# A change to a kernel

A Trainium2 kernel in raw Bass. Each change is traced through the code before it is run; then its result is given, and at the end why.

## The inputs

From the reference program:

~~~python
D_MODEL = 1024
BATCH = 1
SEQ = 256
DEPTH = 2
GRID_W = 64
D_MIX = D_MODEL
GROUP_W = D_MIX // 4
HEAD_DIM = 64
CONV_A_WIDTH = 31
GQA_HEADS = GROUP_W // HEAD_DIM
GQA_KV_HEADS = 2
CHUNK = 128
SGU_GROUPS = GROUP_W // HEAD_DIM
SGU_GROUP_DIM = GROUP_W // SGU_GROUPS
MLA_HEADS = GROUP_W // HEAD_DIM
MLA_Q_LORA = 3 * D_MODEL // 16
MLA_KV_LORA = D_MODEL // 8
MLA_NOPE = 64
MLA_ROPE = 32
MLA_V = GROUP_W // MLA_HEADS
Q_BLOCK = 128
ROPE_THETA = 10000.0
D_FF = 2816
FFN_CONV_WIDTH = 3
DEEPNORM_ALPHA = (2 * DEPTH) ** 0.25
DEEPNORM_BETA = (8 * DEPTH) ** -0.25
LN_EPS = 1e-5
RMS_EPS = 1e-6
SPLIT_SIZES = (2 * GROUP_W,
               GQA_HEADS * HEAD_DIM,
               GQA_KV_HEADS * HEAD_DIM,
               GQA_KV_HEADS * HEAD_DIM,
               2 * GROUP_W,
               MLA_Q_LORA,
               MLA_KV_LORA,
               MLA_ROPE)
D_IN_PROJ = sum(SPLIT_SIZES)
FFN_RESIDUAL = 0.5
SSD_HEADS = 16
SSD_HEAD_DIM = 64
SSD_GROUPS = 2
BLOCK = 128
def setup_inputs(seed=0):
    out = dict(first_inputs(seed))
    for name, value in second_inputs(seed + 1).items():
        if name != "x":
            out[name + "_2"] = value
    return out
def setup_inputs(seed=0):
    import zlib
    import numpy as np
    out = dict(_drawn_inputs(seed))
    spreads = {}
    factors = {'conv_a_b': 6.826,
     'ln_a_g': 8.0,
     'ln_a_b': 8.0,
     'qk_norm_q': 8.0,
     'qk_norm_k': 8.0,
     'sgu_ln_g': 8.0,
     'sgu_ln_b': 8.0,
     'sgu_b': 8.0,
     'mla_q_norm': 8.0,
     'mla_kv_norm': 8.0,
     'ffn_conv_b': 5.047,
     'mem_norm_2': 7.318,
     'mem_knorm_2': 8.0,
     'ssd_conv_b_2': 3.876,
     'attn_bqkv_2': 4.558,
     'attn_qnorm_2': 7.924,
     'attn_knorm_2': 8.0,
     'attn_sinks_2': 117.503,
     'attn_bo_2': 4.145,
     'xattn_norm_2': 8.0,
     'xattn_qnorm_2': 8.0}
    for name, (base, spread) in spreads.items():
        noise = np.random.default_rng([zlib.crc32(name.encode()), seed]).standard_normal(out[name].shape)
        drawn = base * np.exp(spread * noise) if base else spread * noise
        out[name] = __import__('jax').numpy.asarray(drawn.astype(out[name].dtype))
    for name, factor in factors.items():
        out[name] = (out[name] * factor).astype(out[name].dtype)
    return out
~~~

## The kernel

This version passes the check below. Parts that the changes do not touch are left out, as marked.

~~~python
from contextlib import ExitStack
import numpy as np
import concourse.bass as bass
from concourse import mybir
ALU = mybir.AluOpType
ACT = mybir.ActivationFunctionType
F32 = mybir.dt.float32
F32R = mybir.dt.float32r
AX_X = mybir.AxisListType.X
P = 128
T = 256
TT = T // P
D = 1024
KT = D // P
HALF = 512
# ... lines 16 to 24 left out
TAPS_A = 31
# ... lines 26 to 108 left out
def parameter_rows():
# ... lines 110 to 120 left out
    for g, rows in enumerate(groups):
        at = 0
        for name, n in rows:
            where[name] = (g, at, n)
            at += n
# ... lines 126 to 131 stand in the diff
        out += [(f"{tag}.gate{c}", 1), (f"{tag}.up{c}", 1), (f"{tag}.down{c - 1}", 1)]
    return out + [(f"{tag}.down{NCHUNK - 1}", 1)]
# ... lines 134 to 140 stand in the diff
        units += ffn_units(f"ffn1.{l}")
        if l == 0:
            units += [(f"ssd{j}", 1) for j in range(15)] + [("pool", 1)] + [(f"ssdout{j}", 1) for j in range(8)]
        else:
            units += [(f"qkv{j}", 1) for j in (4, 5, 0, 1, 2, 3)] + [(f"swaout{j}", 1) for j in range(4)]
        units += [(f"xq{l}.{j}", 1) for j in range(4)] + [(f"xo{l}.{j}", 1) for j in range(4)]
        units += ffn_units(f"ffn2.{l}")
    units.append(("spare", 1))
# ... lines 149 to 158 left out
    def next(self, sem, k=1):
        key = id(sem)
        self.value[key] = self.value.get(key, 0) + k
        if self.turn is None:
            return self.value[key]
        assert key in self.per, "a semaphore that the loop doesn't declare"
        return self.turn * self.per[key] + self.value[key]
# ... lines 166 to 177 left out
    def claim(self, bank, name):
        self.fills[bank] += 1
        assert name not in self.of, name
        self.of[name] = (bank, self.fills[bank])
        return self.fills[bank]
def attention_heads(kind, buf, l=0):
    heads = []
    if kind in ("gqa", "swa"):
        for h in range(4 if kind == "gqa" else 16):
            r, kv = 64 * (h % 2), h // (2 if kind == "gqa" else 4)
            q, k, v = buf["q"], buf["k"], buf["v"]
            heads.append(dict(
                q=[[q[r:r + 64, h // 2, P * t:P * t + P]] for t in range(TT)],
                k=[k[r:r + 64, kv, :]],
                v=[[v[:, s, 64 * kv:64 * kv + 64] for s in range(TT)]],
                out=(r, 64), tile=buf["tile"] + h // 2, first=h % 2 == 0, last=h % 2 == 1,
                scale=0.125, slope=2.0 ** (-8.0 * (h + 1) / 16) if kind == "swa" else None, h=h))
    elif kind == "mla":
        for h in range(4):
            q, k, v = buf["q"], buf["k"], buf["v"]
            r = 64 * (h % 2)
            heads.append(dict(
                q=[[q[0:96, h, P * t:P * t + P]] for t in range(TT)],
                k=[k[0:96, h, :]],
                v=[[v[:, s, 64 * h:64 * h + 64] for s in range(TT)]],
                out=(r, 64), tile=buf["tile"] + h // 2, first=h % 2 == 0, last=h % 2 == 1,
                scale=96.0 ** -0.5, slope=None, h=h))
    else:
        for h in range(MEM_HEADS):
            q, k, v = buf["q"], buf["k"], buf["v"]
            heads.append(dict(
                q=[[q[:, 2 * h + c, P * t:P * t + P] for c in range(2)] for t in range(TT)],
                k=[k[:, 2 * h + c, :] for c in range(2)],
                v=[[v[:, s, 256 * h + 128 * c:256 * h + 128 * c + 128] for s in range(TT)] for c in range(2)],
                out=(0, 128), tile=2 * h, first=True, last=True, scale=1.0 / 16, slope=None, h=h))
    for d in heads:
        d["keys"] = [P, T] if kind == "swa" else [T, T]
        d["at"] = [0, d["keys"][0]]
    return heads
def mixed_block_kernel(nc, inp, consts, mem_dram, out, upto=None):
# ... lines 218 to 221 left out
    with ExitStack() as ctx:
# ... lines 223 to 226 left out
        bank = [ctx.enter_context(nc.psum_tensor(f"bank{b}", [P, HALF], F32)) for b in range(8)]
# ... lines 228 to 235 left out
        mix = sb("mix", [P, 2 * KT, T])
# ... lines 237 to 241 left out
        st = sb("st", [P, 64])
        eps = sb("eps", [P, 2])
        bn = sb("bn", [P, TT, 2, 6])
        mv = sb("mv", [P, TT, 2])
        sd = sb("sd", [P, TT])
        rs = sb("rs", [P, 4])
# ... lines 248 to 254 left out
        work = sb("work", [P, WORK])
# ... lines 256 to 274 left out
        prob = carve("att", 2, HALF)
# ... lines 276 to 279 left out
        a_acc = carve("mixer", 2, T)
        g_raw = carve("mixer", 3, T)
        a_sq = g_raw[:, 0:2, :]
        a_sd = g_raw[:, 2, :]
        g_sq = carve("mixer", 3, T)
# ... lines 285 to 289 left out
        c_u = carve("mixer", 2, T)
        c_s = carve("mixer", TT, 256)
        sgu_wt = carve("mixer", 4, P)
        sgu_ln = carve("mixer", 2, 256)
        sgu_b = carve("mixer", 4, P, at=0)
        m_c = carve("mixer", 3, T)
        m_sd = carve("mixer", 2, T)
        m_sq = g_sq
        m_q = carve("mixer", 4, T, at=512)
        m_k = carve("mixer", 4, T, at=1536)
        m_v = carve("mixer", TT, 256, at=2560)
        m_kr = carve("mixer", T)
# ... lines 302 to 337 left out
        def cst(name):
            a, w = cols[name]
            return con[:, a:a + w]
        def par_col(name, i=0):
            g, at, _ = prow[name]
            return par[:, g, at + i:at + i + 1]
# ... lines 344 to 349 left out
        mem_out = sem("mem_out")
        mem_in = sem("mem_in")
        unit_passed = sem("unit_passed")
        bank_full = [sem(f"bank_full{b}") for b in range(8)]
# ... lines 354 to 367 left out
        sd_ready = sem("sd_ready")
        var_ready = sem("var_ready")
        center_ready = sem("center_ready")
        silu_ready = sem("silu_ready")
        conv_ready = sem("conv_ready")
        asq_ready = sem("asq_ready")
        anorm_ready = sem("anorm_ready")
        branch_a = sem("branch_a")
        sq_ready = sem("sq_ready")
# ... lines 377 to 379 left out
        svn_ready = sem("svn_ready")
# ... lines 381 to 383 left out
        sv_ready = sem("sv_ready")
# ... lines 385 to 398 left out
        vec_step = sem("vec_step")
# ... lines 400 to 474 left out
        def _(pe):
            seen = Count()
            mm = pe.matmul
            def claim(b, name):
                n = names.claim(b, name)
                if n >= 2:
                    pe.wait_ge(bank_drained[b], n - 1)
                return bank[b]
            def taken(name):
                b, n = names.of[name]
                pe.wait_ge(bank_drained[b], n)
# ... lines 486 to 522 left out
            def pair_fm(unit, b, name):
                w = weights(unit, (KT, 256))
                dst = claim(b, name)
                first = First()
                for j in range(2):
                    ins = feature_major(dst[:, T * j:T * j + T], w, P * j, P, first)
                ins.then_inc(bank_full[b], 1)
            def pair_tm(unit, b, name):
                w = weights(unit, (KT, 256))
                dst = claim(b, name)
                first = First()
                for tt in range(TT):
                    ins = token_major(dst[:, 256 * tt:256 * tt + 256], w, tt, 0, 256, first)
                ins.then_inc(bank_full[b], 1)
# ... lines 537 to 600 left out
            def mean_squares(tag, sq, h):
                pe.wait_ge(sq_ready, seen.next(sq_ready))
# ... lines 603 to 658 left out
                down(len(unit_names) - 1, NCHUNK - 1, None, last=True)
                seen.next(act_split, NCHUNK)
            def ffn(kind, l):
# ... lines 662 to 668 stand in the diff
                    b = h % 2
                    claim(b, f"{tag}.s{h}")
                    for t in range(TT):
                        at, n = d["at"][t], d["keys"][t]
                        for c in range(len(d["k"])):
                            ins = mm(bank[b][:, at:at + n], d["q"][t][c], d["k"][c][:, 0:n],
                                     start=c == 0, stop=c == len(d["k"]) - 1)
                    ins.then_inc(bank_full[b], 1)
                def transposes(h, d):
# ... lines 678 to 680 left out
                    for s in range(TT):
                        for t in range(TT):
                            if P * s >= d["keys"][t]:
                                continue
                            dst = T * s + P * t - (P if s and d["keys"][0] < T else 0)
# ... lines 686 to 703 left out
                scores(0, heads[0])
                scores(1, heads[1])
                for h in range(len(heads) + 1):
                    if h + 2 < len(heads):
                        scores(h + 2, heads[h + 2])
                    if h < len(heads):
# ... lines 710 to 715 stand in the diff
                pair_fm(f"in{l}.0", 0, f"{t}.a")
                pair_fm(f"in{l}.1", 1, f"{t}.ag")
                pair_fm(f"in{l}.2", 2, f"{t}.q")
                w = weights(f"in{l}.3", (KT, 256))
                claim(3, f"{t}.kv")
                first = First()
                feature_major(bank[3][:, 0:T], w, 0, P, first)
# ... lines 723 to 747 stand in the diff
                claim(5, f"{t}.kdup")
                for v in range(2):
                    ins = mm(bank[5][:, T * v:T * v + T], cst(f"dup{v}"), g_raw[:, 2, :], start=True, stop=True)
                ins.then_inc(bank_full[5], 1)
                claim(7, f"{t}.krot")
                for v in range(2):
                    ins = mm(bank[7][:, T * v:T * v + T], cst(f"rotdup{v}"), g_raw[:, 2, :], start=True, stop=True)
# ... lines 755 to 758 left out
                ukv, sw = w[:, 768:1280], w[:, 1280:1792]
# ... lines 760 to 782 left out
                for tt in range(TT):
                    ins = mm(bank[1][:, 256 * tt:256 * tt + 256], m_c[:, 2, P * tt:P * tt + P],
                             ukv.rearrange("p (h c) -> p h c", h=4)[:, :, 64:128], start=True, stop=True)
                ins.then_inc(bank_full[1], 1)
                rot = cst("mla_rot")[64:96, :]
                for hp in range(2):
                    taken(f"{t}.mq{hp}")
                    claim(2 + hp, f"{t}.mqr{hp}")
                    mm(bank[2 + hp][0:96, :], rot, m_q[64:96, 2 * hp:2 * hp + 2, :], start=True,
# ... lines 792 to 822 stand in the diff
                for j in range(4):
                    pair_tm(f"ssd{j}", j % 2, f"sz{j}")
                for j in range(6):
                    pair_fm(f"ssd{4 + j}", 2 + j % 2, f"sx{j}")
# ... lines 827 to 959 left out
        def _(act):
            seen = Count()
            def step(ins):
                ins.then_inc(act_step, 1)
                act.wait_ge(act_step, seen.next(act_step))
            def full(name):
                b, n = names.of[name]
                act.wait_ge(bank_full[b], n)
                return bank[b]
            def taken(name):
                b, n = names.of[name]
                act.wait_ge(bank_drained[b], n)
            def drained(name, ins):
                ins.then_inc(bank_drained[names.of[name][0]], 1)
            def copy(dst, src):
                return act.activation(dst, src, ACT.Copy)
            split_next = [0]
            def split():
                q = split_next[0]
                split_next[0] += 1
                slot, value, begun, n = split_waits(q)
                act.wait_ge(landed[slot], value)
                if begun is not None:
                    act.wait_ge(unit_passed, begun)
                copy(w_hi[:, q % RING, 0:n], raw[:, slot, 0:n]).then_inc(hi_ready, 1)
# ... lines 985 to 1002 left out
            def start():
# ... lines 1004 to 1019 left out
                for j in range(9):
# ... lines 1021 to 1028 left out
                    if j == 3:
                        for tt in range(TT):
                            act.wait_ge(var_ready, seen.next(var_ready))
                            act.activation(sd[:, tt:tt + 1], mv[:, tt, 1:2], ACT.Sqrt,
                                           bias=eps[:, 0:1]).then_inc(sd_ready, 1)
# ... lines 1034 to 1042 left out
            def squares(raw, h):
                act.activation(x_sq[:, 2 * h:2 * h + 2, :], raw[:, 2 * h:2 * h + 2, :],
                               ACT.Square).then_inc(sq_ready, 1)
            def deviation(tag, h):
                b = full(f"{tag}.ms{h}")
                drained(f"{tag}.ms{h}", act.activation(x_sd[:, h, :], b[:, 0:T], ACT.Sqrt, bias=eps[:, 1:2]))
            def norm(tag, l):
                if tag in ("mix", "ffn"):
                    for tt in range(TT):
                        act.wait_ge(var_ready, seen.next(var_ready))
                        act.activation(sd[:, tt:tt + 1], mv[:, tt, 1:2], ACT.Sqrt,
                                       bias=eps[:, 0:1]).then_inc(sd_ready, 1)
# ... lines 1055 to 1061 left out
            def rms_of_stream(tag, l):
                for tt in range(TT):
                    if (tag, l) == ("ffn1_norm_2", 0):
                        act.wait_ge(var_ready, seen.next(var_ready))
# ... lines 1066 to 1069 left out
                    act.activation(sd[:, tt:tt + 1], st[:, tt:tt + 1], ACT.Sqrt, scale=1.0 / D,
                                   bias=eps[:, 1:2]).then_inc(sd_ready, 1)
# ... lines 1072 to 1075 left out
            def ffn(kind, l):
                tag = f"{kind}.{l}"
                def chunk(c, name, turn):
                    b, n = names.of[name]
                    act.wait_ge(bank_full[b], n if turn is None else turn + n)
                    act.activation(f_silu[:, c % 2, :], bank[b][:, :], ACT.Silu).then_inc(bank_drained[b], 1)
# ... lines 1082 to 1091 left out
            def convffn(l):
                tag = f"conv{l}"
                cw, cb = prow[f"ffn_conv_w{l}a"][0], prow[f"ffn_conv_w{l}b"][0]
                def center(c, name, dst, tile0, turn):
                    b, n = names.of[name]
                    act.wait_ge(bank_full[b], n if turn is None else turn + n)
                    for j in range(2):
                        t = tile0 + 2 * c + j
                        at = bass.ds(44 + t, 1) if turn is None else bass.ds(turn * 4 + 44 + t, 1)
                        ins = act.activation(dst[:, c % 2, j, :], bank[b][:, T * j:T * j + T], ACT.Identity,
                                             scale=par[:, cw, at], bias=par[:, cb, at])
                    ins.then_inc(center_ready, 1)
                def chunk(c, turn):
# ... lines 1105 to 1110 left out
                    act.activation(f_silu[:, c % 2, :], f_gate[:, c % 2, :, :], ACT.Silu).then_inc(silu_ready, 1)
                split()
                split()
                chunk(0, None)
                with act.Fori(0, TURNS, 1) as i:
                    for c in (1, 2):
                        split_in_loop(tag, 3 * c + 1, i)
# ... lines 1118 to 1124 stand in the diff
                        g = sum(e["last"] for e in heads[:h])
                        b = full(f"{tag}.o{g}")
                        if len(d["v"]) == 2:
                            drained(f"{tag}.o{g}", copy(mix[:, d["tile"]:d["tile"] + 2, :], b[:, :]))
                        else:
                            drained(f"{tag}.o{g}", copy(mix[:, d["tile"], :], b[:, 0:T]))
                for h, d in enumerate(heads):
                    act.wait_ge(max_ready, seen.next(max_ready))
                    b = full(f"{tag}.s{h}")
                    for t in range(TT):
                        at, n = d["at"][t], d["keys"][t]
                        src = b if d["slope"] is None else prob[:, h % prob.shape[1], :]
                        ins = act.activation(prob[:, h % prob.shape[1], at:at + n], src[:, at:at + n], ACT.Exp,
                                             scale=d["scale"], bias=nmax[:, h % 2, t:t + 1],
                                             accum_out=expsum[:, h % 2, t:t + 1])
                    if d["slope"] is None:
                        drained(f"{tag}.s{h}", ins)
                    else:
                        act.activation(sinkexp[:, h % 2, :], nmax[:, h % 2, :], ACT.Exp,
                                       bias=w_sink[:, 0, h:h + 1]).then_inc(exp_ready, 1)
                    if h >= 1:
# ... lines 1146 to 1151 stand in the diff
            def turned_probs(h, heads, tag):
                b = full(f"{tag}.p{h}")
                n = sum(heads[h]["keys"])
                drained(f"{tag}.p{h}", copy(prob_t[:, h % 2, 0:n], b[:, 0:n]))
            def mixer(l):
# ... lines 1157 to 1163 left out
                drained(f"{t}.q", copy(g_raw[:, 0:2, :], b[:, :]))
                split()
                b = full(f"{t}.kv")
                copy(g_raw[:, 2, :], b[:, 0:T])
                drained(f"{t}.kv", copy(g_v[:, :, :], b[:, T:2 * T]))
                taken(f"{t}.q")
# ... lines 1170 to 1206 stand in the diff
                for hp in range(2):
                    b = full(f"{t}.mk{hp}")
# ... lines 1209 to 1225 stand in the diff
                for j in range(4):
                    split()
                    b = full(f"sz{j}")
                    drained(f"sz{j}", act.activation(s_z[:, :, 256 * j:256 * j + 256], b[:, :], ACT.Silu))
                for j in range(6):
                    split()
                    b = full(f"sx{j}")
                    for e in range(2):
                        k = 2 * j + e
                        ins = act.activation(s_x[:, k, :], b[:, T * e:T * e + T], ACT.Identity,
                                             scale=par_col("ssd_conv_w_2", 36 + k), bias=par_col("ssd_conv_b_2", k))
# ... lines 1237 to 1258 left out
                for tt in range(TT):
                    for h in range(2):
                        b = full(f"sxt{tt}{h}")
                        drained(f"sxt{tt}{h}", copy(s_xtok[:, tt, HALF * h:HALF * h + HALF], b[:, :]))
                b = full("sbt")
                drained("sbt", copy(s_btok[:, :, :], b[:, 0:2 * P]))
# ... lines 1265 to 1267 left out
                for k in range(4):
                    b = full(f"spo{k}")
                    for j in range(2):
                        ins = act.activation(mix[:, 8 + 2 * k + j, :], b[:, T * j:T * j + T], ACT.Copy,
                                             scale=par_col("pool_scale_2", 2 * k + j))
                    drained(f"spo{k}", ins)
                for g in range(2):
                    b = full(f"sst{g}")
                    drained(f"sst{g}", copy(s_state[:, g, :], b[:, :]))
# ... lines 1277 to 1279 left out
                for g in range(2):
                    for tt in range(TT):
# ... lines 1282 to 1286 left out
                        act.activation(st[:, 16 + i:17 + i], st[:, 8 + i:9 + i], ACT.Sqrt,
                                       scale=1.0 / HALF, bias=eps[:, 1:2]).then_inc(sd_ready, 1)
                for b in (0, 2):
                    full(f"sy.t{b}")
                    for j in range(2):
                        k = 2 * b + j
                        ins = act.activation(mix[:, k, :], bank[b][:, T * j:T * j + T], ACT.Identity,
                                             scale=par_col("ssd_norm_2", k))
                    drained(f"sy.t{b}", ins)
                out_rows(8)
            def activate_xbc(j):
                taken(f"sx{j}")
                act.activation(s_x[:, 2 * j:2 * j + 2, :], s_x[:, 2 * j:2 * j + 2, :], ACT.Silu).then_inc(xbc_ready, 1)
            def swa():
                def projected(j):
# ... lines 1302 to 1308 left out
                    act.activation(w_sq[:, 2 * j:2 * j + 2, :], w_raw[:, 2 * j:2 * j + 2, :],
                                   ACT.Square).then_inc(sq_ready, 1)
# ... lines 1311 to 1351 left out
        def _(dve):
            seen = Count()
            def step(ins):
                ins.then_inc(vec_step, 1)
                dve.wait_ge(vec_step, seen.next(vec_step))
            def full(name):
                b, n = names.of[name]
                dve.wait_ge(bank_full[b], n)
                return bank[b]
            def taken(name):
                b, n = names.of[name]
                dve.wait_ge(bank_drained[b], n)
            def drained(name, ins):
                ins.then_inc(bank_drained[names.of[name][0]], 1)
            def stt(out, in0, scalar, in1, op0, op1):
                return dve.scalar_tensor_tensor(out=out, in0=in0, scalar=scalar, in1=in1, op0=op0, op1=op1)
            def tt_(out, in0, in1, op):
                return dve.tensor_tensor(out=out, in0=in0, in1=in1, op=op)
            def spread(ap, n):
                return ap.unsqueeze(1).broadcast_to([ap.shape[0], n, ap.shape[1]])
# ... lines 1372 to 1377 left out
            def split():
                q = split_next[0]
                split_next[0] += 1
                slot, _, _, n = split_waits(q)
                dve.wait_ge(hi_ready, q + 1)
                tt_(w_lo[:, q % RING, 0:n], raw[:, slot, 0:n], w_hi[:, q % RING, 0:n].bitcast(F32),
                    ALU.subtract).then_inc(unit_split, 1)
# ... lines 1385 to 1544 left out
                def taps(c, name, dst, tile0, turn):
                    dve.wait_ge(center_ready, seen.next(center_ready))
                    b, n = names.of[name]
                    for g, side in ((wa, 0), (wb, 1)):
                        for j in range(2):
                            t = tile0 + 2 * c + j
                            w = par[:, g, bass.ds(t, 1) if turn is None else bass.ds(turn * 4 + t, 1)]
                            part = dst[:, c % 2, j, 1:T] if side == 0 else dst[:, c % 2, j, 0:T - 1]
                            src = bank[b][:, T * j:T * j + T - 1] if side == 0 else bank[b][:, T * j + 1:T * j + T]
                            ins = stt(part, src, w, part, ALU.mult, ALU.add)
                        if side == 0:
                            step(ins)
                    ins.then_inc(bank_drained[b], 1)
# ... lines 1558 to 1578 left out
            def attention(heads, tag, prob=prob, behind={}):
# ... lines 1580 to 1586 left out
                        dve.tensor_scalar(nmax[:, h % 2, :], rmax[:, h % 2, :], -d["scale"], None,
                                          ALU.mult).then_inc(max_ready, 1)
# ... lines 1589 to 1597 left out
                    dve.tensor_scalar(nmax[:, h % 2, :], rmax[:, h % 2, :], -d["scale"], w_sink[:, 1, h:h + 1],
                                      ALU.mult, ALU.min).then_inc(max_ready, 1)
                def finish(h):
# ... lines 1601 to 1609 left out
                    for t in range(TT):
                        part = prob[:, h % prob.shape[1], d["at"][t]:d["at"][t] + d["keys"][t]]
# ... lines 1612 to 1620 left out
            def mixer(l):
# ... lines 1622 to 1626 left out
                drained(f"{t}.a", tt_(a_pad[:, :, PAD_A:PAD_A + T], two(b[:, :]), two(gate_a[:, :]), ALU.mult))
                taken(f"{t}.a")
                g = prow[f"conv_a_w{l}"][0]
                for j in range(2):
# ... lines 1631 to 1637 stand in the diff
                                dve.wait_ge(vec_step, i * 4 + done - 1 + 2 * k + j)
                                stt(a_acc[:, j, :], a_pad[:, j, bass.ds(i * 2 + tap0 + k, T)],
# ... lines 1640 to 1648 stand in the diff
                step(dve.reciprocal(g_sd[:, :, :], g_sd[:, :, :]))
                stt(g_raw[:, 0:2, :], g_raw[:, 0:2, :], par_col("qk_norm_q", l), g_sd[:, 0:2, :], ALU.mult, ALU.mult)
# ... lines 1651 to 1663 stand in the diff
                stt(m_c[0:64, 1, :], m_c[0:64, 1, :], par_col("mla_q_norm", 2 * l + 1)[0:64], m_sd[0:64, 0, :],
# ... lines 1665 to 1676 stand in the diff
                b = full(f"{t}.krot")
                drained(f"{t}.krot", tt_(g_sd[:, 0:2, :], two(b[:, :]), spread(cst("rope_sin"), 2), ALU.mult))
                b = full(f"{t}.kdup")
                drained(f"{t}.kdup", tt_(g_k[:, :, :], two(b[:, :]), spread(cst("rope_cos"), 2), ALU.mult))
                taken(f"{t}.kdup")
                tt_(g_q[:, :, :], g_q[:, :, :], g_t[:, :, :], ALU.add)
                tt_(g_k[:, :, :], g_k[:, :, :], g_sd[:, 0:2, :], ALU.add).then_inc(rot_ready, 1)
                for hp in range(2):
                    b = full(f"{t}.mqr{hp}")
                    drained(f"{t}.mqr{hp}", tt_(two(m_t[64:96, hp, :]), two(b[64:96, :]),
                                                spread(cst("mla_sin")[64:96, :], 2), ALU.mult))
                tt_(m_q[64:96, :, :], m_q[64:96, :, :], spread(cst("mla_cos")[64:96, :], 4), ALU.mult)
                b = full(f"{t}.mkr")
                drained(f"{t}.mkr", tt_(m_sd[64:96, 0, :], b[64:96, 0:T], cst("mla_sin")[64:96, :], ALU.mult))
                step(tt_(m_kr[64:96, :], m_kr[64:96, :], cst("mla_cos")[64:96, :], ALU.mult))
                tt_(m_q[64:96, :, :], m_q[64:96, :, :],
# ... lines 1693 to 1708 stand in the diff
                         [lambda: dve.wait_ge(branch_a, l + 1), all_taken("o0", "o1"), all_taken("c0", "c1"),
                          all_taken("o2", "o3")])
            def ssd():
                for _ in range(5):
                    split()
                for j in range(6):
# ... lines 1715 to 1717 left out
                    for lag in (1, 2, 3):
                        for e in range(2):
                            k = 2 * j + e
                            part = s_x[:, k, lag:T]
# ... lines 1722 to 1730 left out
                drained("sdt", tt_(two(s[0]), two(b[:, 0:32]), spread(s_head[:, 0, :], 2), ALU.add))
# ... lines 1732 to 1780 left out
                def across():
                    for g in range(2):
                        b = full(f"syo{g}")
                        drained(f"syo{g}", tt_(prob[:, g, :].rearrange("p (h c) -> p h c", c=64),
# ... lines 1785 to 1791 left out
                def within(g):
                    for tt in range(TT):
                        b = full(f"syd{g}{tt}")
                        drained(f"syd{g}{tt}", tt_(half(tt, g), b[:, :], half(tt, g), ALU.add))
# ... lines 1796 to 1874 left out
        def _(pool):
            seen = Count()
            def step(ins):
                ins.then_inc(pool_step, 1)
                pool.wait_ge(pool_step, seen.next(pool_step))
            def full(name):
                b, n = names.of[name]
                pool.wait_ge(bank_full[b], n)
# ... lines 1883 to 1937 left out
            def ssd():
# ... lines 1939 to 1944 left out
                for k, w in enumerate(POOL_WINDOWS):
# ... lines 1946 to 1961 left out
                    pool.tensor_tensor(out=mix[:, 8 + 2 * k:10 + 2 * k, :], in0=bufs[0][:, :, POOL_PAD:],
                                       in1=p_u[:, :, POOL_PAD:], op=ALU.subtract).then_inc(pool_ready, 1)
# ... lines 1964 to 1986 left out
        def _(sp):
# ... lines 1988 to 2004 left out
            def columns(name, w, c0, n):
                s = turn_for(name)
                sp.dma_start(slot(name, n), source(w, c0, n)).then_inc(s, 16)
# ... lines 2008 to 2011 left out
            def start():
                sp.dma_start(memx[:, :, :], inp["mem_2"][0].rearrange("(t p) d -> p t d", p=P)).then_inc(memx_in, 16)
                sp.wait_ge(stage_clear, 1)
                for dst, src in stage_loads(True):
                    sp.dma_start(dst, src).then_inc(early_in, 16)
                late, sent = stage_loads(False), 0
                for j in range(8):
# ... lines 2019 to 2022 left out
                    if j >= 2:
                        upto_row = STAGE_DMAS * (j - 1) // 6
                        for dst, src in late[sent:upto_row]:
                            sp.dma_start(dst, src).then_inc(stage_in, 16)
# ... lines 2027 to 2036 stand in the diff
                sp.dma_start(raw[0:64, k, 384:768], inp["mla_w_uq"][l, P:192, :]).then_inc(s, 16)
                sp.dma_start(raw[:, k, 768:1280], inp["mla_w_ukv"][l]).then_inc(s, 16)
                sp.dma_start(raw[:, k, 1280:1792].rearrange("p (g q) -> p g q", g=4),
# ... lines 2040 to 2119 left out
~~~

## The check

Each version is built for the chip and then run in the instruction-level simulator with its race detector on. The run must end, and the outputs must be finite and agree with the reference within bounds. A version can fail by a data race, a semaphore race, a deadlock, NaN or inf, wrong values, a read of memory that it has not written, or a refusal by the build. The simulator fills memory that was never written with NaN and refuses most reads of bytes that still belong to an earlier tile. The race detector takes semaphore waits and drains, with what follows from them, as order. Queue order serves between TensorE's matmuls and transposes, except in the row-tile case below; on another engine it does not order a compute instruction's write after an earlier compute instruction's read, whatever the distance. It also counts as data races, when nothing orders them, two engines on one PSUM bank and 32-partition quadrant, reads included; two matmuls from different row tiles of one tiling mode into one bank and quadrant; and two Pool instructions in which different Q7 cores both read or both write the same 16 partitions, the cores being counted from each operand's start partition. A wait on an engine's compute instruction covers its earlier compute instructions. Most reads of SBUF or PSUM bytes last written under another tensor's name are refused, padding included.

## Change 1, to the kernel above

~~~diff
--- before.py
+++ after.py
@@ -126,6 +126,7 @@
         assert at <= P
     return len(groups), where
 RAW_UNITS = {"mla0": "m0.mv", "mla1": "m1.mv", "pool": "spo3"}
+IN_ORDER = (0, 1, 2, 3, 6, 7, 4, 5)
 def ffn_units(tag):
     out = [(f"{tag}.gate0", 1), (f"{tag}.up0", 1)]
     for c in range(1, NCHUNK):
@@ -134,7 +135,7 @@
 def weight_units():
     units = [(f"mem{j}", 1) for j in range(8)]
     for l in range(2):
-        units += [(f"in{l}.{j}", 1) for j in range(8)] + [(f"mla{l}", 4)]
+        units += [(f"in{l}.{j}", 1) for j in IN_ORDER] + [(f"mla{l}", 4)]
         units += [(f"out{l}.{j}", 1) for j in range(4)]
         units += ffn_units(f"conv{l}")
     for l in range(2):
@@ -662,7 +663,7 @@
                 ffn_any(f"{kind}.{l}", f"{kind}_norm_2{l}")
             def convffn(l):
                 ffn_any(f"conv{l}", f"mix{l}")
-            def attention(heads, tag, prob=prob, normed=()):
+            def attention(heads, tag, prob=prob, normed=(), behind={}):
                 def scores(h, d):
                     if h in normed:
                         pe.wait_ge(norm_ready, seen.next(norm_ready))
@@ -710,6 +711,8 @@
                         transposes(h, heads[h])
                     if h >= 1:
                         values(h - 1, heads[h - 1])
+                    if h in behind:
+                        behind[h]()
             def mixer(l):
                 t = f"m{l}"
                 turned("x0" if l == 0 else "ffn0")
@@ -723,25 +726,25 @@
                 for tt in range(TT):
                     ins = token_major(bank[3][:, T + P * tt:T + P * tt + P], w, tt, P, P, first)
                 ins.then_inc(bank_full[3], 1)
-                pair_fm(f"in{l}.4", 0, f"{t}.u")
-                pair_tm(f"in{l}.5", 1, f"{t}.sv")
                 pair_fm(f"in{l}.6", 2, f"{t}.cq")
+                pe.wait_ge(sq_ready, seen.next(sq_ready))
+                claim(4, f"{t}.qms")
+                mm(bank[4][:, :], cst("mean64"), g_sq[:, 0:2, :], start=True, stop=True).then_inc(bank_full[4], 1)
+                claim(5, f"{t}.kms")
+                mm(bank[5][:, 0:T], cst("mean64"), g_sq[:, 2, :], start=True, stop=True).then_inc(bank_full[5], 1)
                 w = weights(f"in{l}.7", (KT, 160))
                 claim(3, f"{t}.ckv")
                 first = First()
                 feature_major(bank[3][:, 0:T], w, 0, P, first)
                 ins = feature_major(bank[3][0:96, T:2 * T], w, 64, 96, first)
                 ins.then_inc(bank_full[3], 1)
-                pe.wait_ge(sq_ready, seen.next(sq_ready))
-                claim(4, f"{t}.qms")
-                mm(bank[4][:, :], cst("mean64"), g_sq[:, 0:2, :], start=True, stop=True).then_inc(bank_full[4], 1)
-                claim(5, f"{t}.kms")
-                mm(bank[5][:, 0:T], cst("mean64"), g_sq[:, 2, :], start=True, stop=True).then_inc(bank_full[5], 1)
+                pair_fm(f"in{l}.4", 0, f"{t}.u")
                 pe.wait_ge(sq_ready, seen.next(sq_ready))
                 claim(6, f"{t}.cms")
                 mm(bank[6][:, 0:T], cst("ones"), m_sq[:, 0, :], start=True, stop=False)
                 mm(bank[6][:, 0:T], cst("ones")[0:64, :], m_sq[0:64, 1, :], start=False, stop=True)
                 mm(bank[6][:, T:2 * T], cst("ones"), m_sq[:, 2, :], start=True, stop=True).then_inc(bank_full[6], 1)
+                pair_tm(f"in{l}.5", 1, f"{t}.sv")
                 pe.wait_ge(norm_ready, seen.next(norm_ready))
                 claim(4, f"{t}.qrot")
                 mm(bank[4][:, :], cst("rot_q"), g_raw[:, 0:2, :], start=True, stop=True).then_inc(bank_full[4], 1)
@@ -792,31 +795,35 @@
                        stop=True).then_inc(bank_full[2 + hp], 1)
                 claim(6, f"{t}.mkr")
                 mm(bank[6][0:96, 0:T], rot, m_kr[64:96, :], start=True, stop=True).then_inc(bank_full[6], 1)
-                pe.wait_ge(sv_ready, seen.next(sv_ready))
-                taken(f"{t}.sw")
-                for j in range(2):
-                    b = 4 + j
-                    claim(b, f"{t}.c{j}")
-                    for e in range(2):
-                        g = 2 * j + e
-                        for n in range(TT):
-                            dst = bank[b][64 * e:64 * e + 64, P * n:P * n + P]
-                            mm(dst, c_s[:, n, 64 * g:64 * g + 64], sgu_wt[:, g, :], start=True, stop=False)
-                            ins = mm(dst, cst("ones")[0:1, 0:64], sgu_b[0:1, g, :], start=False, stop=True)
-                    ins.then_inc(bank_full[b], 1)
-                pe.wait_ge(conv_ready, seen.next(conv_ready))
-                claim(7, f"{t}.amean")
-                for j in range(2):
-                    ins = mm(bank[7][:, 0:T], cst("mean256"), a_acc[:, j, :], start=j == 0, stop=j == 1)
-                ins.then_inc(bank_full[7], 1)
-                pe.wait_ge(asq_ready, seen.next(asq_ready))
-                claim(7, f"{t}.avar")
-                for j in range(2):
-                    ins = mm(bank[7][:, 0:T], cst("mean256"), a_sq[:, j, :], start=j == 0, stop=j == 1)
-                ins.then_inc(bank_full[7], 1)
+                def branch_c():
+                    pe.wait_ge(sv_ready, seen.next(sv_ready))
+                    taken(f"{t}.sw")
+                    for j in range(2):
+                        b = 6 + j
+                        claim(b, f"{t}.c{j}")
+                        for e in range(2):
+                            g = 2 * j + e
+                            for n in range(TT):
+                                dst = bank[b][64 * e:64 * e + 64, P * n:P * n + P]
+                                mm(dst, c_s[:, n, 64 * g:64 * g + 64], sgu_wt[:, g, :], start=True, stop=False)
+                                ins = mm(dst, cst("ones")[0:1, 0:64], sgu_b[0:1, g, :], start=False, stop=True)
+                        ins.then_inc(bank_full[b], 1)
+                def mean_a():
+                    pe.wait_ge(conv_ready, seen.next(conv_ready))
+                    claim(7, f"{t}.amean")
+                    for j in range(2):
+                        ins = mm(bank[7][:, 0:T], cst("mean256"), a_acc[:, j, :], start=j == 0, stop=j == 1)
+                    ins.then_inc(bank_full[7], 1)
+                def variance_a():
+                    pe.wait_ge(asq_ready, seen.next(asq_ready))
+                    claim(7, f"{t}.avar")
+                    for j in range(2):
+                        ins = mm(bank[7][:, 0:T], cst("mean256"), a_sq[:, j, :], start=j == 0, stop=j == 1)
+                    ins.then_inc(bank_full[7], 1)
                 pe.wait_ge(rot_ready, seen.next(rot_ready, 2))
                 attention(attention_heads("gqa", dict(q=g_q, k=g_k, v=g_v, tile=2))
-                          + attention_heads("mla", dict(q=m_q, k=m_k, v=m_v, tile=6)), t)
+                          + attention_heads("mla", dict(q=m_q, k=m_k, v=m_v, tile=6)), t,
+                          behind={1: branch_c, 2: mean_a, 5: variance_a})
                 out_rows([f"out{l}.{j}" for j in range(4)], f"{t}.out")
             def ssd():
                 turned("mix_norm_20")
@@ -1118,7 +1125,7 @@
                         split_in_loop(tag, 3 * c + 2, i)
                         chunk(c, i)
                 after_ffn(tag)
-            def attention(heads, tag, prob=prob):
+            def attention(heads, tag, prob=prob, behind={}):
                 def result(h):
                     d = heads[h]
                     if d["last"]:
@@ -1146,6 +1153,8 @@
                         turned_probs(h - 1, heads, tag)
                     if h >= 2:
                         result(h - 2)
+                    if h in behind:
+                        behind[h]()
                 turned_probs(len(heads) - 1, heads, tag)
                 for h in (len(heads) - 2, len(heads) - 1):
                     result(h)
@@ -1170,37 +1179,33 @@
                 taken(f"{t}.kv")
                 act.activation(g_sq[:, :, :], g_raw[:, :, :], ACT.Square).then_inc(sq_ready, 1)
                 split()
-                b = full(f"{t}.u")
+                split()
                 act.wait_ge(mem_out, 32)
-                drained(f"{t}.u", act.activation(c_u[:, :, :], b[:, :], ACT.Gelu_apprx_tanh))
-                split()
-                b = full(f"{t}.sv")
-                drained(f"{t}.sv", act.activation(c_s[:, :, :], b[:, :], ACT.Gelu_apprx_tanh))
-                split()
                 b = full(f"{t}.cq")
                 copy(m_c[:, 0, :], b[:, 0:T])
                 drained(f"{t}.cq", copy(m_c[0:64, 1, :], b[0:64, T:2 * T]))
-                split()
-                b = full(f"{t}.ckv")
-                copy(m_c[:, 2, :], b[:, 0:T])
-                drained(f"{t}.ckv", copy(m_kr[64:96, :], b[64:96, T:2 * T]))
                 b = full(f"{t}.qms")
                 drained(f"{t}.qms", act.activation(g_sd[:, 0:2, :], b[:, :], ACT.Sqrt, bias=eps[:, 1:2]))
                 b = full(f"{t}.kms")
                 drained(f"{t}.kms", act.activation(g_sd[:, 2, :], b[:, 0:T], ACT.Sqrt, bias=eps[:, 1:2]))
+                split()
+                b = full(f"{t}.ckv")
+                copy(m_c[:, 2, :], b[:, 0:T])
+                drained(f"{t}.ckv", copy(m_kr[64:96, :], b[64:96, T:2 * T]))
                 taken(f"{t}.cq")
                 taken(f"{t}.ckv")
                 act.activation(m_sq[:, 0, :], m_c[:, 0, :], ACT.Square)
                 act.activation(m_sq[0:64, 1, :], m_c[0:64, 1, :], ACT.Square)
                 act.activation(m_sq[:, 2, :], m_c[:, 2, :], ACT.Square).then_inc(sq_ready, 1)
+                split()
                 b = full(f"{t}.cms")
                 act.activation(m_sd[:, 0, :], b[:, 0:T], ACT.Sqrt, scale=1.0 / 192, bias=eps[:, 1:2])
                 drained(f"{t}.cms", act.activation(m_sd[:, 1, :], b[:, T:2 * T], ACT.Sqrt, scale=1.0 / 128,
                                                    bias=eps[:, 1:2]))
-                act.wait_ge(var_ready, seen.next(var_ready))
-                act.activation(sd[:, 0:TT], mv[:, :, 1], ACT.Sqrt, bias=eps[:, 0:1]).then_inc(sd_ready, 1)
-                b = full(f"{t}.sw")
-                drained(f"{t}.sw", copy(sgu_wt[:, :, :], b[:, :]))
+                b = full(f"{t}.u")
+                drained(f"{t}.u", act.activation(c_u[:, :, :], b[:, :], ACT.Gelu_apprx_tanh))
+                b = full(f"{t}.sv")
+                drained(f"{t}.sv", act.activation(c_s[:, :, :], b[:, :], ACT.Gelu_apprx_tanh))
                 for hp in range(2):
                     b = full(f"{t}.mq{hp}")
                     drained(f"{t}.mq{hp}", copy(m_q[0:96, 2 * hp:2 * hp + 2, :], b[0:96, :]))
@@ -1209,17 +1214,25 @@
                     drained(f"{t}.mk{hp}", copy(m_k[0:64, 2 * hp:2 * hp + 2, :], b[0:64, :]))
                 b = full(f"{t}.mv")
                 drained(f"{t}.mv", copy(m_v[:, :, :], b[:, :]))
-                taken(f"{t}.amean")
-                act.activation(a_sq[:, :, :], a_acc[:, :, :], ACT.Square).then_inc(asq_ready, 1)
-                b = full(f"{t}.avar")
-                drained(f"{t}.avar", act.activation(a_sd[:, :], b[:, 0:T], ACT.Sqrt, bias=eps[:, 0:1]))
-                act.wait_ge(anorm_ready, seen.next(anorm_ready))
-                for j in range(2):
-                    ins = act.activation(mix[:, j, :], a_acc[:, j, :], ACT.Silu, scale=par_col("ln_a_g", 2 * l + j),
-                                         bias=par_col("ln_a_b", 2 * l + j))
-                ins.then_inc(branch_a, 1)
+                act.wait_ge(var_ready, seen.next(var_ready))
+                act.activation(sd[:, 0:TT], mv[:, :, 1], ACT.Sqrt, bias=eps[:, 0:1]).then_inc(sd_ready, 1)
+                b = full(f"{t}.sw")
+                drained(f"{t}.sw", copy(sgu_wt[:, :, :], b[:, :]))
+                def squares_a():
+                    taken(f"{t}.amean")
+                    act.activation(a_sq[:, :, :], a_acc[:, :, :], ACT.Square).then_inc(asq_ready, 1)
+                def deviation_a():
+                    b = full(f"{t}.avar")
+                    drained(f"{t}.avar", act.activation(a_sd[:, :], b[:, 0:T], ACT.Sqrt, bias=eps[:, 0:1]))
+                def activate_a():
+                    act.wait_ge(anorm_ready, seen.next(anorm_ready))
+                    for j in range(2):
+                        ins = act.activation(mix[:, j, :], a_acc[:, j, :], ACT.Silu,
+                                             scale=par_col("ln_a_g", 2 * l + j), bias=par_col("ln_a_b", 2 * l + j))
+                    ins.then_inc(branch_a, 1)
                 attention(attention_heads("gqa", dict(q=g_q, k=g_k, v=g_v, tile=2))
-                          + attention_heads("mla", dict(q=m_q, k=m_k, v=m_v, tile=6)), t)
+                          + attention_heads("mla", dict(q=m_q, k=m_k, v=m_v, tile=6)), t,
+                          behind={4: squares_a, 6: deviation_a, 7: activate_a})
                 out_rows(4)
             def ssd():
                 split()
@@ -1631,7 +1644,8 @@
                     dve.tensor_scalar(a_acc[:, j, :], a_pad[:, j, 0:T], par[:, g, j:j + 1],
                                       par_col("conv_a_b", 2 * l + j), ALU.mult, ALU.add).then_inc(vec_step, 1)
                 done = seen.next(vec_step, 2)
-                for tap0 in range(1, TAPS_A, 6):
+                def taps(part, done):
+                    tap0 = 1 + 6 * part
                     with dve.Fori(0, 3, 1) as i:
                         for k in range(2):
                             for j in range(2):
@@ -1640,9 +1654,13 @@
                                     par[:, g, bass.ds(i * 4 + 2 * (tap0 + k) + j, 1)], a_acc[:, j, :],
                                     ALU.mult, ALU.add).then_inc(vec_step, 1)
                     done = seen.next(vec_step, 12)
-                    split()
-                dve.wait_ge(vec_step, done)
-                dve.memset(st[:, 34:35], 0.0).then_inc(conv_ready, 1)
+                    dve.wait_ge(vec_step, done)
+                    return done
+                done = taps(0, done)
+                split()
+                taps(1, done)
+                split()
+                split()
                 dve.wait_ge(mem_out, 32)
                 taken(f"{t}.qms")
                 taken(f"{t}.kms")
@@ -1651,13 +1669,8 @@
                 stt(g_raw[:, 2, :], g_raw[:, 2, :], par_col("qk_norm_k", l), g_sd[:, 2, :],
                     ALU.mult, ALU.mult).then_inc(norm_ready, 1)
                 dve.wait_ge(norm_ready, seen.next(norm_ready))
-                taken(f"{t}.sv")
-                for tt in range(TT):
-                    ins = dve.bn_stats(bn[:, tt, 0, :], c_s[:, tt, :])
-                step(ins)
-                for tt in range(TT):
-                    ins = dve.bn_aggr(mv[:, tt, :], bn[:, tt, 0, :])
-                ins.then_inc(var_ready, 1)
+                split()
+                split()
                 taken(f"{t}.cms")
                 step(dve.reciprocal(m_sd[:, :, :], m_sd[:, :, :]))
                 stt(m_c[:, 0, :], m_c[:, 0, :], par_col("mla_q_norm", 2 * l), m_sd[:, 0, :], ALU.mult, ALU.mult)
@@ -1665,12 +1678,13 @@
                     ALU.mult, ALU.mult)
                 stt(m_c[:, 2, :], m_c[:, 2, :], par_col("mla_kv_norm", l), m_sd[:, 1, :],
                     ALU.mult, ALU.mult).then_inc(latent_ready, 1)
-                dve.wait_ge(sd_ready, seen.next(sd_ready))
-                step(dve.reciprocal(rs[:, 0:TT], sd[:, 0:TT]))
-                for tt in range(TT):
-                    ins = dve.tensor_scalar(c_s[:, tt, :], c_s[:, tt, :], mv[:, tt, 0:1], rs[:, tt:tt + 1],
-                                            ALU.subtract, ALU.mult)
-                ins.then_inc(svn_ready, 1)
+                taken(f"{t}.sv")
+                for tt in range(TT):
+                    ins = dve.bn_stats(bn[:, tt, 0, :], c_s[:, tt, :])
+                step(ins)
+                for tt in range(TT):
+                    ins = dve.bn_aggr(mv[:, tt, :], bn[:, tt, 0, :])
+                ins.then_inc(var_ready, 1)
                 b = full(f"{t}.qrot")
                 drained(f"{t}.qrot", tt_(g_t[:, :, :], two(b[:, :]), spread(cst("rope_sin"), 2), ALU.mult))
                 tt_(g_q[:, :, :], g_raw[:, 0:2, :], spread(cst("rope_cos"), 2), ALU.mult)
@@ -1693,16 +1707,32 @@
                     m_t[64:96, :, :].rearrange("p a (b c) -> p (a b) c", b=2), ALU.add)
                 tt_(m_k[64:96, :, :], spread(m_kr[64:96, :], 4), spread(m_sd[64:96, 0, :], 4),
                     ALU.add).then_inc(rot_ready, 1)
-                for j in range(2):
-                    b = full(f"{t}.c{j}")
-                    drained(f"{t}.c{j}", tt_(mix[:, 4 + j, :], b[:, 0:T], c_u[:, j, :], ALU.mult))
-                b = full(f"{t}.amean")
-                drained(f"{t}.amean", tt_(a_acc[:, :, :], a_acc[:, :, :], spread(b[:, 0:T], 2), ALU.subtract))
-                taken(f"{t}.avar")
-                step(dve.reciprocal(a_sd[:, :], a_sd[:, :]))
-                tt_(a_acc[:, :, :], a_acc[:, :, :], spread(a_sd[:, :], 2), ALU.mult).then_inc(anorm_ready, 1)
+                dve.wait_ge(sd_ready, seen.next(sd_ready))
+                step(dve.reciprocal(rs[:, 0:TT], sd[:, 0:TT]))
+                for tt in range(TT):
+                    ins = dve.tensor_scalar(c_s[:, tt, :], c_s[:, tt, :], mv[:, tt, 0:1], rs[:, tt:tt + 1],
+                                            ALU.subtract, ALU.mult)
+                ins.then_inc(svn_ready, 1)
+                def more_taps(part):
+                    done = taps(part, seen.next(vec_step, 0))
+                    if part == 4:
+                        dve.memset(st[:, 34:35], 0.0).then_inc(conv_ready, 1)
+                def gate_c():
+                    for j in range(2):
+                        b = full(f"{t}.c{j}")
+                        drained(f"{t}.c{j}", tt_(mix[:, 4 + j, :], b[:, 0:T], c_u[:, j, :], ALU.mult))
+                def center_a():
+                    b = full(f"{t}.amean")
+                    drained(f"{t}.amean", tt_(a_acc[:, :, :], a_acc[:, :, :], spread(b[:, 0:T], 2), ALU.subtract))
+                def scale_a():
+                    taken(f"{t}.avar")
+                    step(dve.reciprocal(a_sd[:, :], a_sd[:, :]))
+                    tt_(a_acc[:, :, :], a_acc[:, :, :], spread(a_sd[:, :], 2), ALU.mult).then_inc(anorm_ready, 1)
+                more_taps(2)
                 attention(attention_heads("gqa", dict(q=g_q, k=g_k, v=g_v, tile=2))
-                          + attention_heads("mla", dict(q=m_q, k=m_k, v=m_v, tile=6)), t)
+                          + attention_heads("mla", dict(q=m_q, k=m_k, v=m_v, tile=6)), t,
+                          behind={0: lambda: more_taps(3), 1: lambda: more_taps(4), 2: gate_c, 3: center_a,
+                                  6: scale_a})
                 def all_taken(*what):
                     return lambda: [taken(f"{t}.{w}") for w in what]
                 out_rows([f"out{l}.{j}" for j in range(4)],
@@ -2027,10 +2057,8 @@
                         sent = upto_row
             def mixer(l):
                 w = inp["w_in"][l]
-                for j in range(6):
-                    columns(f"in{l}.{j}", w, 256 * j, 256)
-                columns(f"in{l}.6", w, 1536, 256)
-                columns(f"in{l}.7", w, 1728, 160)
+                for j in IN_ORDER:
+                    columns(f"in{l}.{j}", w, *((1728, 160) if j == 7 else (256 * j, 256)))
                 name = f"mla{l}"
                 s, k = turn_for(name), place[name][1]
                 sp.dma_start(raw[:, k, 0:384], inp["mla_w_uq"][l, 0:P, :]).then_inc(s, 16)
~~~

### Trace

1. The hunks in order.
 - `IN_ORDER` makes the in-projection units 0,1,2,3,6,7,4,5, in `weight_units` and in the SP loads.
 - PE `attention` gains `behind`, run at the end of trip h.
 - PE mixer: cq (bank 2), qms (4), kms (5), ckv (3), u (0), cms (6), sv (1).
 - PE branch_c moves from banks 4/5 to 6/7, inside trip 1; amean (bank 7) goes to trip 2 and avar (bank 7) to trip 5.
 - ACT: `behind`, splits and copies reordered, var/sd and sw after mv; `squares_a`, `deviation_a`, `activate_a` at 4, 6, 7.
 - DVE: taps parts 0 and 1 early, 2 before attention, 3 and 4 in trips 0 and 1; bn_stats, svn and gates moved.
 - SP: the column loop follows `IN_ORDER`.

2. Do the loads and the unit list still agree? `weight_units` and SP both use `IN_ORDER`; j=7 still gives (1728,160), and j=6 gives 256*6=1536, width 256. PE calls `in.6`, `in.7`, `in.4`, `in.5` in that order. The body of `split_waits`, which returns n, is left out; PE and SP address units by name. Agreement holds in the printed lines.

3. Are there enough ACT splits? Old visible splits after q: one before kv, then u, sv, cq, ckv: five. New: one before kv, two before cq, one before ckv, one before cms: five. Taking the one before kv as unit 5 (in7), units 6 and 7 (in4, in5) are split before cq is awaited, and the next two, out0 and out1, before ckv and before cms. Every unit awaited is split first.

4. DVE splits: old, five after tap parts. New: one after part 0, two after part 1, two after norm. Also five. Units 5, 6 and 7 precede `taken(qms)`, and qms needs PE only past cq (unit 4). Units 6 and 7 need `hi_ready` 7 and 8. ACT issues both before cq is awaited. PE then does u (6), cms, sv (7), and only then waits for norm_ready, which DVE issued earlier. No cycle here.

5. Shared g_sq and m_sq: can ACT overwrite squares PE still reads? ACT runs `full(qms)` and `full(kms)` before the m_sq squares, and those matmuls are the readers. Closed. The second sq_ready increment comes after full kms, so it cannot meet PE's first wait. m_c and m_kr are read by the squares or DVE after `taken(cq)`/`taken(ckv)`. The `mem_out` wait stands before m_c, the first write after g_sq, as it formerly stood before c_u; g_sd and c_u follow it.

6. Tap counting. Let two initial increments bring vec_step to N. Part 0, i=0,k=0,j=0 waits N-1, the completion of a_acc[0]; j=1 waits N; k=1,j=0 waits N+1, which is that j=0 tap. Last trip i=2,k=1,j=1 waits N+8-1+3=N+10, which is a_acc[1]'s previous tap. The loop adds 12, then `wait_ge(vec_step, done)` with N+12. Part 1 starts from this value. For later parts, could `seen.next(vec_step, 0)` be stale? It returns the current count including intervening `step` calls; increments come in DVE order. Parts 0..4 give tap0=1,7,13,19,25 with three trips of two: taps 1 to 30. Complete once each. Part 4's conv_ready follows the full wait.

7. The a_pad lifetime is now longer: parts 2 to 4 read it after ACT has written m_q, m_k, m_v. Is a_pad under the explicit offsets 512 to 3072? Its carve is left out. a_acc was live across the m_q writes in the old code, so the explicit range cannot hold a_acc; the line placing a_pad does not show. Nothing printed gives an overlap, but the doubt stays.

8. svn: DVE bn_stats, step, bn_aggr, var_ready. ACT waits var_ready after mv, writes sd, increments sd_ready; DVE waits after rot_ready. PE meanwhile needs mq/mk/mv drained by ACT, which precede that wait. Does the later draining of sw block? Its bank is left out. If it were 6, `claim(6, mkr)` would wait for it, and ACT reaches sw after mv, which PE posts before mkr; var_ready comes from DVE before qrot. Sharing with mq/mk/mv would be trouble, but no printed line shows it.

9. Branch C in trip 1: PE has done scores(3), transposes(1), values(0). c0 claims 6 after mkr, drained by DVE; c1 claims 7 after mk1. DVE gate_c at 2 reads them through `full`. mean_a in trip 2 waits for conv_ready (DVE trip 1) and c1's drain (DVE trip 2). The attention banks for p and o are partly left out, so only claims order them.

10. Continue by hand with the two scores ahead. DVE trip 3 needs scores(3), issued by PE in trip 1, then amean from PE trip 2; that trip needs finish(2), available by DVE trip 3 before its `behind`, and exp(2). ACT trip 4 needs max(4) and scores(4) from PE trip 2, then `taken(amean)`: met. PE trip 5 needs asq_ready from ACT trip 4, scores(7) freed by exp(5), and finish(5), which comes before DVE's `scale_a` with either placement of `finish`. ACT trip 6 takes p5 from PE trip 5, then avar. DVE trip 6 then scales, and ACT trip 7 finds anorm_ready. No loop closes.

11. a_sq and a_sd lie in g_raw. `squares_a` waits `taken(amean)`, after DVE had drained qrot, kdup and krot and read g_raw; the matmul readers were awaited by those `full` calls. `scale_a` writes a_acc after `taken(avar)`, which covers ACT's square read; `center_a` writes after `full(amean)`, covering PE's read. mix tiles 0,1 (A), 2,3 (gqa), 4,5 (C), 6,7 (mla) are disjoint, and out_rows waits `branch_a` and `taken(c0,c1)`. The Trainium skill page on PSUM wants bank and quadrant guarded; each c, amean and avar claim waits for the preceding drain.

12. Weighing: the counts, splits, drains and handshakes close. The riskiest new accesses are the late a_pad reads, whose layout is left out, and the amean/avar claims on bank 7 inside attention, closed by `claim`'s drained wait and the trip order of step 10. A pass is forecast.

Verdict before the run: it passes the check (chance of passing: 77 in 100).

### Result

The version passed the check.

## Why change 1 passed

A near version failed with a data race:

~~~text
RaceCondition: Single-core race (core 0)
WRITE(work) without proper synchronization with prior op READ(work) that updates mem_out to 32, but this WRITE only waited on mem_out >= 0. The prior op is SDMA packets on SWDGE queue 0 (qPoolDynamic) engines 0,1,2,3,4,5,6,7,8,9,10,11,12,13,14,15 (#3 on engine 0).
Prior Instruction I-12282 :  PL DMACopy wait:S[bank_drained3]>=3 out=[dt.float32@mem_keys_values_set+262144:[[2048, 128], [1, 2048]]] in=[dt.float32@work_set+13056:[[15104, 128], [1, 2048]]] queue=qPoolDynamic mode=Copy oob_is_err=True cce_op=AluOpType.bypass single_packet=False ant_dge_precooked=False  update:S[mem_out]+=16
[cut]
~~~

From that version to this one:

~~~diff
--- before.py
+++ after.py
@@ -1181,4 +1181,5 @@
                 split()
                 split()
+                act.wait_ge(mem_out, 32)
                 b = full(f"{t}.cq")
                 copy(m_c[:, 0, :], b[:, 0:T])
@@ -1189,5 +1190,4 @@
                 drained(f"{t}.kms", act.activation(g_sd[:, 2, :], b[:, 0:T], ACT.Sqrt, bias=eps[:, 1:2]))
                 split()
-                act.wait_ge(mem_out, 32)
                 b = full(f"{t}.ckv")
                 copy(m_c[:, 2, :], b[:, 0:T])
~~~

The easiest place to break was the guard on `work`. Pool DMAs copy the memory keys and values out of it and raise `mem_out` by 16 each, and `act.wait_ge(mem_out, 32)` holds ACT until two are complete. The old order put that wait before the first write after `g_sq`, the `c_u` Gelu. The change makes the `m_c` copies that first write, with the `g_sd` square roots next, and the wait stands ahead of them, before `full(f"{t}.cq")`.

In the near version the wait came only after `split()`, before `full(f"{t}.ckv")`. The two `cq` copies and both `g_sd` writes were then outside it. The message fits that: a WRITE to `work` waited on `mem_out >= 0`, while I-12282 reads 2048 elements per partition from offset 13056, ending exactly at the row step 15104. The writer is cut; it is likely one of those four. DVE's own `dve.wait_ge(mem_out, 32)` follows taps and does not order ACT's earlier writes.

The deciding rule is the message's, with the Trainium skill page on DMA behind it: only the full completion increment shows that a DMA is done. The moved bank 6 and 7 users are kept apart by `claim`, and the handshakes inside attention close by trip order.

On a chip. No chip run of this version is shown, and a pass in the simulator leaves that open.

The trace in hindsight. The forecast was right. Step 5 held the deciding fact, that the `mem_out` wait stands before `m_c` and `g_sd`, but gave it one sentence. It never asked what the DMA still reads, and step 12 named other accesses as the riskiest.

Step 4 is false in "need `hi_ready` 7 and 8": `dve.wait_ge(hi_ready, q + 1)` uses a running q, and `weight_units` lists eight `mem` units first, so in layer 0 in4 and in5 are q 14 and 15, needing 15 and 16. The relative order still closes.

Step 3 took its first unit number as given, and steps 7, 8 and 9 rested on left-out carves, banks and claims. The pass settles that a late `a_pad` read raises no race and that the `sw` bank gives no deadlock, in the simulator.

To carry over. When a reordering makes different instructions the first writers of a region that an outgoing DMA still reads, check on each writing engine that the wait for the DMA's full completion count stands before its new first write.
